# A change to a kernel

A Trainium2 kernel in Tile for eight cores. Each change is traced through the code before it is run; then its result is given, and at the end why.

## The inputs

From the reference program:

~~~python
D_MODEL = 2048
BATCH = 1
SEQ = 256
DEPTH = 1
CHUNK = 64
HEAD_DIM = 64
SWA_HEADS = (D_MODEL // 2) // HEAD_DIM
SWA_KV_HEADS = 2
SWA_GROUP = SWA_HEADS // SWA_KV_HEADS
WINDOW = 128
WINDOW_CHUNKS = WINDOW // CHUNK
BAND = WINDOW_CHUNKS * CHUNK
SB_HEADS = (D_MODEL // 2) // HEAD_DIM
SB_BLOCK = 128
NUM_BUCKETS = 32
MAX_DISTANCE = 128
W_QA = SWA_HEADS * HEAD_DIM
W_KVA = SWA_KV_HEADS * HEAD_DIM
W_SB = SB_HEADS * HEAD_DIM
MIX_WIDTH = W_QA + W_SB
IN_WIDTH = W_QA + 2 * W_KVA + 3 * W_SB
SPLITS = (W_QA, W_QA + W_KVA, W_QA + 2 * W_KVA, W_QA + 2 * W_KVA + W_SB, W_QA + 2 * W_KVA + 2 * W_SB)
D_FF = -(-8 * D_MODEL // (3 * 256)) * 256
N_MOD = 6
EPS = 1e-6
kernel_name = "hybrid_swa_sink_stickbreak_adaln_block"
_drawn_inputs = setup_float32
def setup_float32(seed: int = 0) -> dict:
    key = jax.random.key(0)
    ks = jax.random.split(key, 20)
    f32 = jnp.float32
    nrm = lambda k, shape, s: jax.random.normal(k, shape, f32) * s
    return {
        "x": nrm(ks[0], (BATCH, SEQ, D_MODEL), 1.0),
        "c": nrm(ks[1], (BATCH, D_MODEL), 1.0),
        "w_ada": nrm(ks[2], (DEPTH, D_MODEL, N_MOD * D_MODEL), 0.5 * D_MODEL ** -0.5),
        "b_ada": nrm(ks[3], (DEPTH, N_MOD * D_MODEL), 0.01),
        "g_mix": 1.0 + nrm(ks[4], (DEPTH, D_MODEL), 0.02),
        "w_in": nrm(ks[5], (DEPTH, D_MODEL, IN_WIDTH), D_MODEL ** -0.5),
        "b_in": nrm(ks[6], (DEPTH, IN_WIDTH), 0.02),
        "rel_bias": nrm(ks[7], (NUM_BUCKETS, SWA_HEADS), 0.5),
        "sinks": nrm(ks[8], (DEPTH, SWA_HEADS), 1.0),
        "g_out_a": 1.0 + nrm(ks[9], (DEPTH, W_QA), 0.02),
        "g_out_b": 1.0 + nrm(ks[10], (DEPTH, W_SB), 0.02),
        "w_o": nrm(ks[11], (DEPTH, MIX_WIDTH, D_MODEL), MIX_WIDTH ** -0.5),
        "b_o": nrm(ks[12], (DEPTH, D_MODEL), 0.02),
        "g_ffn": 1.0 + nrm(ks[13], (DEPTH, D_MODEL), 0.02),
        "w_gate": nrm(ks[14], (DEPTH, D_MODEL, D_FF), D_MODEL ** -0.5),
        "w_up": nrm(ks[15], (DEPTH, D_MODEL, D_FF), D_MODEL ** -0.5),
        "w_down": nrm(ks[16], (DEPTH, D_FF, D_MODEL), D_FF ** -0.5),
        "g_final": 1.0 + nrm(ks[17], (D_MODEL,), 0.02),
    }
def setup_float32(seed=0):
    import zlib
    import numpy as np
    out = dict(_drawn_inputs(seed))
    spreads = {}
    factors = {'b_ada': 3.798,
     'g_mix': 8.0,
     'b_in': 3.714,
     'sinks': 8.0,
     'g_out_a': 8.0,
     'g_out_b': 8.0,
     'b_o': 8.0,
     'g_ffn': 8.0,
     'g_final': 2.838}
    for name, (base, spread) in spreads.items():
        noise = np.random.default_rng([zlib.crc32(name.encode()), seed]).standard_normal(out[name].shape)
        drawn = base * np.exp(spread * noise) if base else spread * noise
        out[name] = __import__('jax').numpy.asarray(drawn.astype(out[name].dtype))
    for name, factor in factors.items():
        out[name] = (out[name] * factor).astype(out[name].dtype)
    return out
def setup_inputs():
    return {k: jnp.asarray(v).astype(jnp.bfloat16) for k, v in setup_float32(0).items()}
~~~

## The kernel

This version passes the check below.

~~~python
import math
import numpy as np
import ml_dtypes
import concourse.bass as bass
from concourse import mybir
BF = mybir.dt.bfloat16
F32 = mybir.dt.float32
F16 = mybir.dt.float16
AF = mybir.ActivationFunctionType
OP = mybir.AluOpType
AX = mybir.AxisListType
ALL = ("core_a", "core_b", "hbm")
EPS = 1e-6
def input_shard_spec():
    return {
        "x": (None, None, ALL),
        "g_mix": (None, ALL),
        "w_in": (None, ALL, None),
        "rel_bias": (None, ALL),
        "sinks": (None, ALL),
        "g_out_a": (None, ALL),
        "g_out_b": (None, ALL),
        "w_o": (None, None, ALL),
        "b_o": (None, ALL),
        "g_ffn": (None, ALL),
        "w_gate": (None, None, ALL),
        "w_up": (None, None, ALL),
        "w_down": (None, ALL, None),
        "g_final": (ALL,),
    }
def t5_bucket(rel):
    n = np.abs(rel)
    nf = np.maximum(n, 1).astype(np.float32)
    scale = np.float32(math.log(128 / 8))
    large = 8 + (np.log(nf / np.float32(8)) / scale * np.float32(8)).astype(np.int32)
    large = np.minimum(large, 15)
    return (rel > 0).astype(np.int32) * 16 + np.where(n < 8, n, large)
def bucket_rows():
    rel = np.arange(320) - 191
    er = np.zeros((32, 320))
    bucket = t5_bucket(rel)
    ok = (rel >= -127) & (rel <= 127)
    er[bucket[ok], np.arange(320)[ok]] = 1
    return er.astype(ml_dtypes.bfloat16)
def kernel(tc, ins, outs):
    nc = tc.nc
    G = [list(range(8))]
    groups = nc.inline_tensor(np.eye(2).astype(np.float32), name="groups")
    edram = nc.inline_tensor(bucket_rows(), name="buckets")
    ET = mybir.EngineType
    from contextlib import ExitStack
    with ExitStack() as es:
        es.enter_context(tc.manual_schedule())
        sb = es.enter_context(tc.sbuf_pool(name="sb", bufs=1))
        pp = es.enter_context(tc.psum_pool(name="pp", bufs=8))
        dr = es.enter_context(tc.tile_pool(name="dr", bufs=1, space=bass.MemoryType.DRAM))
        sb4 = es.enter_context(tc.sbuf_pool(name="sb4", bufs=5))
        sbs = es.enter_context(tc.sbuf_pool(name="sbs", bufs=3))
        def T(shape, dt, name):
            return sb.tile(shape, dt, name=name)
        def TB(shape, dt, name):
            return sb4.tile(shape, dt, name=name, tag="big")
        def TS(shape, dt, name, tag):
            return sbs.tile(shape, dt, name=name, tag=tag)
        def bank(dt=F32):
            n = 512 if dt == F32 else 1024
            return pp.tile([128, n], dt, name="ps", tag="ps")
        def mm(out, lhsT, rhs, start, stop):
            nc.tensor.matmul(out, lhsT, rhs, start=start, stop=stop, skip_group_check=True)
        ident_t = T([128, 128], BF, "ident")
        ident = ident_t[:]
        flip = T([128, 128], BF, "flip")
        negtri16 = T([128, 128], F16, "negtri16")
        mneg = T([128, 128], BF, "mneg")
        zsel = T([128, 136], BF, "zsel")
        warm = T([128, 512], BF, "warm")
        onesb = warm[:, 0:128]
        er = T([32, 320], BF, "er")
        x_own = T([128, 2, 256], BF, "x_own")
        ccol = T([128, 16], BF, "ccol")
        ada1 = [TB([128, 4, 2, 256], BF, f"ada1{q}") for q in range(4)]
        sbw = es.enter_context(tc.sbuf_pool(name="sbw", bufs=1))
        w_in = sbw.tile([128, 2, 4352], BF, name="w_in", tag="wA")
        ada2 = sbw.tile([128, 16, 3, 256], BF, name="ada2", tag="wbig")
        adag = T([128, 16, 256], BF, "adag")
        w_o = T([128, 16, 256], BF, "w_o")
        rows1 = T([14, 128], BF, "rows1")
        rows2 = T([9, 128], BF, "rows2")
        vrow = T([1, 192], BF, "vrow")
        relb = T([32, 2], BF, "relb")
        sink = T([128, 2], BF, "sink")
        st1_r = T([128, 8, 2], F32, "st1_r")
        rkv = T([128, 8, 256], F16, "rkv")
        rqa = T([128, 8, 256], F16, "rqa")
        rqs = T([128, 8, 256], F16, "rqs")
        rks = T([128, 8, 256], F16, "rks")
        rvs = T([128, 8, 256], F16, "rvs")
        og = [T([128, 8, 260], BF, f"og{t}") for t in range(2)]
        yg = [T([128, 8, 260], BF, f"yg{t}") for t in range(2)]
        x1r = [T([128, 256], BF, f"x1r{t}") for t in range(2)]
        gr = T([128, 256], BF, "gr")
        gt2a = rkv[:].bitcast(BF)
        rk_part = rkv[:, 0:2, :].rearrange("p r f -> p (r f)")
        rk_all = rkv[:, 2:4, :].rearrange("p r f -> p (r f)")
        gt2r = T([128, 256], BF, "gt2r")
        rD0 = rks[:].bitcast(BF).rearrange("p r f -> p (r f)")
        rD1 = rvs[:].bitcast(BF)
        fin = [rqa[:].bitcast(BF), rqs[:].bitcast(BF)]
        recvs = [r[:] for r in (st1_r, rkv, rqa, rqs, rks, rvs, *og, *yg, *x1r, gr, gt2r)]
        NR = len(recvs)
        cc = es.enter_context(tc.collective(replica_groups=G, shared_outs=recvs, sems=NR + 28))
        sem_iter = iter(cc.sems)
        def bcast(dst, src, **kw):
            sem = next(sem_iter)
            inc = cc.remote_dma_broadcast_einops(dst, src, remote_sem=sem, **kw)
            cc.wait_inc(sem, inc, acquire=[dst])
        def gather(dst, src):
            bcast(dst, src, repeat="R p f -> S p R f")
        def gather_bits(dst, src):
            sem = next(sem_iter)
            I32 = mybir.dt.int32
            inc = cc.remote_dma_broadcast_einops(dst.bitcast(I32), src.bitcast(I32), remote_sem=sem, repeat="R p f -> S p R f")
            cc.wait_inc(sem, inc, acquire=[dst])
        def a2a_tok(dst, src, pat):
            bcast(dst, src, rearrange=pat, sizes={"S": 8})
        winv = ins["w_in"][0].rearrange("(b p) c -> p b c", p=128)
        nc.sync.dma_start(out=w_in[:, 0, 1280:2304], in_=winv[:, 0, 1280:2304])
        spid = nc.sync.partition_id()
        gpid = nc.gpsimd.partition_id()
        nc.scalar.dma_start(out=x_own[:], in_=ins["x"][0].rearrange("(t p) d -> p t d", p=128))
        nc.scalar.dma_start(out=ccol[:], in_=ins["c"][0].rearrange("(p k) -> p k", p=128))
        nc.scalar.dma_start(out=relb[:], in_=ins["rel_bias"][:, :])
        nc.scalar.dma_start(out=er[:], in_=edram[:, :])
        nc.scalar.preload_act_table_set("natural_log_exp_and_others")
        nc.vector.memset(warm[:], 1.0)
        wps = bank()
        def warm_up(n):
            for i in range(n):
                mm(wps[:], warm[:, 0:128], warm[:], True, True)
        warm_up(8)
        qaZ = T([128, 2, 256], F16, "qaZ")
        qsZ = T([128, 2, 256], F16, "qsZ")
        nc.vector.memset(qaZ[:], 0.0)
        nc.vector.memset(qsZ[:], 0.0)
        pn = T([128, 2, 2, 256], F16, "pn")
        nc.vector.memset(pn[:, 1, :, 0:64], 0.0)
        onesf = T([128, 128], F32, "onesf")
        nc.vector.memset(onesf[:], 1.0)
        nhalf = T([128, 2], F32, "nhalf")
        nc.vector.memset(nhalf[:], -0.5)
        for z in (ident_t, flip, negtri16, mneg, zsel):
            nc.vector.memset(z[:], 0.0)
        epsc = T([128, 1], F32, "epsc")
        nc.vector.memset(epsc[:], EPS)
        st1 = T([128, 2], F32, "st1")
        for t in range(2):
            junk = TS([128, 256], F32, f"junkx{t}", "junk")
            nc.vector.scalar_tensor_tensor(out=junk[:], in0=x_own[:, t, :], scalar=1.0, in1=x_own[:, t, :], op0=OP.mult, op1=OP.mult, accum_out=st1[:, t:t + 1])
        cact = T([128, 16], F16, "cact")
        ce = T([128, 16], F32, "ce")
        nc.scalar.activation(out=ce[:], in_=ccol[:], func=AF.Exp, scale=-1.0)
        nc.vector.tensor_scalar(ce[:], ce[:], 1.0, None, OP.add)
        nc.vector.reciprocal(out=ce[:], in_=ce[:])
        nc.vector.tensor_tensor(out=cact[:], in0=ce[:], in1=ccol[:], op=OP.mult)
        cactf = T([128, 16], F32, "cactf")
        nc.vector.tensor_tensor(out=cactf[:], in0=ce[:], in1=ccol[:], op=OP.mult)
        ones16 = T([128, 128], F16, "ones16")
        nc.vector.memset(ones16[:], 1.0)
        hist = []
        depth = [4]
        SYNC = mybir.DependencyInfo(mybir.DependencyClass.Sync, mybir.DependencyReason.DATA)
        def ld(out, in_):
            i = nc.sync.dma_start(out=out, in_=in_)
            if len(hist) >= depth[0]:
                tc.add_manual_dep(i.ins, hist[-depth[0]].ins.name, SYNC, reason="prefetch depth")
            hist.append(i)
        adav = ins["w_ada"][0].rearrange("(p k) (j c) -> p k j c", p=128, j=6)
        for q in range(4):
            for j in range(2):
                ld(ada1[q][:, :, j, :], adav[:, 4 * q:4 * q + 4, j, bass.ds(spid * 256, 256)])
        trow = T([1, 320, 2], BF, "trow")
        for h in range(2):
            ps = bank()
            mm(ps[0:1, 0:320], relb[:, h:h + 1], er[:], True, True)
            nc.vector.tensor_copy(out=trow[:, :, h], in_=ps[0:1, 0:320])
        warm_up(3)
        skew = dr.tile([640], BF, name="skew")
        nc.sync.dma_start(out=skew[:].rearrange("(p f) -> p f", p=1), in_=trow[:].rearrange("p u h -> p (u h)"))
        for lo, hi in ((1280, 2304), (2304, 3328), (1024, 1280), (0, 1024), (3328, 4352)):
            if hi - lo > 256:
                for b in range(2):
                    if lo != 1280 or b:
                        ld(w_in[:, b, lo:hi], winv[:, b, lo:hi])
            else:
                ld(w_in[:, :, lo:hi], winv[:, :, lo:hi])
                bsk = T([128, 192, 2], BF, "bsk")
                nc.sync.dma_start(out=bsk[:].rearrange("p k h -> p (k h)"), in_=bass.AP(skew[:].tensor, skew[:].offset, [[2, 128], [1, 384]]))
        def ld_ada2(j):
            for q in range(4):
                ld(ada2[:, 4 * q:4 * q + 4, j, :], adav[:, 4 * q:4 * q + 4, 2 + j, bass.ds(spid * 256, 256)])
        def r2(ap):
            return ap.rearrange("o (b p) -> (o b) p", p=128)
        gq = nc.gpsimd
        badv = ins["b_ada"][0].rearrange("(j c) -> j c", j=6)
        gq.dma_start(out=rows1[0:2, :], in_=r2(ins["g_mix"][:, :]))
        for b in range(2):
            gq.dma_start(out=rows1[2 + 6 * b:8 + 6 * b, :], in_=badv[:, bass.ds(gpid * 256 + 128 * b, 128)])
        gather(st1_r[:], st1[:])
        def select(tile, step, base, mult, op, fill):
            nc.gpsimd.affine_select(out=tile[:], in_=tile[:], pattern=[[step, 128]], compare_op=op, fill=fill, base=base, channel_multiplier=mult)
        select(ident_t, -1, 0, 1, OP.not_equal, 1.0)
        select(negtri16, 1, 0, -1, OP.is_ge, -1.0)
        select(mneg, 1, -1, -1, OP.is_ge, -30000.0)
        select(flip, 1, -127, 1, OP.not_equal, 1.0)
        kv = gpid // 4
        mine = T([128, 2], F32, "mine")
        gq.dma_start(out=mine[:], in_=groups[bass.ds(kv, 1), :].to_broadcast([128, 2]))
        bq = ins["b_in"][0]
        b3 = bq[1280:4352].rearrange("(j c) -> j c", j=3)
        gq.dma_start(out=rows2[0:3, :], in_=b3[:, bass.ds(gpid * 128, 128)])
        gq.dma_start(out=rows2[3:4, :], in_=ins["b_in"][:, bass.ds(gpid * 128, 128)])
        gq.dma_start(out=rows2[4:5, 0:64], in_=ins["b_in"][:, bass.ds(kv * 64 + 1024, 64)])
        gq.dma_start(out=rows2[4:5, 64:128], in_=ins["b_in"][:, bass.ds(kv * 64 + 1024, 64)])
        gq.dma_start(out=vrow[:, 0:64], in_=ins["b_in"][:, bass.ds(kv * 64 + 1152, 64)])
        gq.dma_start(out=vrow[:, 64:192], in_=ins["b_in"][:, bass.ds(gpid * 128 + 3328, 128)])
        gq.dma_start(out=rows2[5:6, :], in_=ins["g_out_a"][:, :])
        gq.dma_start(out=rows2[6:7, :], in_=ins["g_out_b"][:, :])
        gq.dma_start(out=rows2[7:9, :], in_=r2(ins["g_ffn"][:, :]))
        gq.dma_start(out=sink[:], in_=ins["sinks"][:, :].to_broadcast([128, 2]))
        bo_row = T([1, 256], BF, "bo_row")
        gq.dma_start(out=bo_row[:], in_=ins["b_o"][:, :])
        gsend = T([128, 256], BF, "gsend")
        gt2 = T([128, 256], BF, "gt2")
        grow = T([128, 256], BF, "grow")
        nc.vector.memset(grow[:], 0.0)
        gq.dma_start(out=grow[0:1, :], in_=ins["b_ada"][:, bass.ds(gpid * 256 + 5 * 2048, 256)])
        def late_small():
            gq.dma_start(out=gsend[:], in_=ins["g_final"][:].unsqueeze(0).to_broadcast([128, 256]))
        def cast(src, dt, name):
            t = T([128, 128], dt, name)
            nc.vector.tensor_copy(out=t[:], in_=src)
            return t
        ident16 = cast(ident, F16, "ident16")
        negones16 = T([128, 128], F16, "negones16")
        nc.vector.memset(negones16[:], -1.0)
        identf = cast(ident, F32, "identf")
        fold = T([128, 2, 16], F32, "fold")
        nc.vector.tensor_reduce(out=fold[:, 0, :], in_=ident.rearrange("p (g e) -> p g e", e=8), axis=AX.X, op=OP.add)
        nc.vector.tensor_reduce(out=fold[:, 1, :], in_=ident.rearrange("p (r a) -> p a r", a=16), axis=AX.X, op=OP.add)
        maf = T([128, 128], F32, "maf")
        nc.vector.tensor_copy(out=maf[:].rearrange("p (g e) -> p g e", e=8), in_=fold[:, 0, :].unsqueeze(2).to_broadcast([128, 16, 8]))
        nc.vector.tensor_copy(out=zsel[:, 7:135:8], in_=fold[:, 1, :])
        fold16 = T([128, 16], F16, "fold16")
        nc.vector.tensor_copy(out=fold16[:], in_=fold[:, 1, :])
        def rstd_of(ssq, n, name, w):
            ms = T([128, w], F32, name + "_ms")
            r = T([128, w], F32, name + "_r")
            nc.vector.tensor_scalar(ms[:], ssq, 1.0 / n, EPS, OP.mult, OP.add)
            nc.gpsimd.tensor_tensor(out=r[:], in0=ms[:], in1=nhalf[:, 0:w], op=OP.pow)
            return r
        def rstd_act(ssq, n, name, w):
            r = T([128, w], F32, name + "_r")
            nc.scalar.activation(out=r[:], in_=ssq, func=AF.Ln, scale=1.0 / n, bias=epsc[:, 0:1])
            nc.scalar.activation(out=r[:], in_=r[:], func=AF.Exp, scale=-0.5)
            return r
        def bcast_cols(r, name):
            d = TS([128, 2, 128], BF, name + "_d", "junk")
            nc.vector.tensor_scalar(d[:, 0, :], identf[:], r[:, 0:1], None, OP.mult)
            nc.vector.scalar_tensor_tensor(out=d[:, 1, :], in0=identf[:], scalar=r[:, 0:1], in1=d[:, 0, :], op0=OP.mult, op1=OP.subtract)
            ps = bank()
            for i in range(2):
                mm(ps[:, 0:128], onesb, d[:, i, :], i == 0, i == 1)
            o = T([128, 128], F32, name + "_b")
            nc.scalar.copy(out=o[:], in_=ps[:, 0:128])
            return o
        ssx = T([128, 2], F32, "ssx")
        nc.vector.tensor_reduce(out=ssx[:], in_=st1_r[:].rearrange("p r s -> p s r"), axis=AX.X, op=OP.add)
        rx = rstd_act(ssx[:], 2048, "rx", 2)
        xn = T([128, 2, 256], F16, "xn")
        for t in range(2):
            nc.vector.tensor_scalar(xn[:, t, :], x_own[:, t, :], rx[:, t:t + 1], None, OP.mult)
        mp1 = bank()
        def mod1(q, j):
            for b in range(2):
                for k in range(4 * q, 4 * q + 4):
                    mm(mp1[:, 2 * j + b:2 * j + b + 1], ada1[q][:, k - 4 * q, j, 128 * b:128 * b + 128], cact[:, k:k + 1], q == 0 and j == 0 and b == 0 and k == 0, k == 15)
        for q in range(2):
            for j in range(2):
                mod1(q, j)
                warm_up(1)
        xnp = bank(F16)
        for t in range(2):
            for b in range(2):
                nc.tensor.transpose(xnp[:, b * 256 + t * 128:b * 256 + t * 128 + 128], xn[:, t, b * 128:b * 128 + 128], ident16[:])
        c1p = bank(BF)
        nc.tensor.transpose(c1p[:, 0:14], rows1[:], ident[0:14, 0:14])
        cv1 = T([128, 14], F32, "cv1")
        nc.vector.tensor_copy(out=cv1[:], in_=c1p[:, 0:14])
        for q in range(2, 4):
            for j in range(2):
                mod1(q, j)
                warm_up(1 if q + j < 4 else 4)
        sh1 = T([128, 2], F32, "sh1")
        A1 = T([128, 2], F32, "A1")
        bad = cv1[:, 2:14].rearrange("p (b j) -> p j b", j=6)
        nc.vector.tensor_tensor(out=sh1[:], in0=mp1[:, 0:2], in1=bad[:, 0, :], op=OP.add)
        nc.vector.tensor_tensor(out=A1[:], in0=mp1[:, 2:4], in1=bad[:, 1, :], op=OP.add)
        nc.vector.scalar_tensor_tensor(out=A1[:], in0=A1[:], scalar=1.0, in1=cv1[:, 0:2], op0=OP.add, op1=OP.mult)
        hT = T([128, 2, 256], F16, "hT")
        for b in range(2):
            nc.vector.tensor_scalar(hT[:, b, :], xnp[:, b * 256:b * 256 + 256], A1[:, b:b + 1], sh1[:, b:b + 1], OP.mult, OP.add)
        bm = T([128, 2, 192], BF, "bm")
        for h in range(2):
            nc.gpsimd.tensor_copy(out=bm[:, h, :], in_=bsk[:, :, h])
        nc.gpsimd.memset(bm[0:64, :, 0:64], -1e30)
        nc.gpsimd.memset(bm[64:128, :, 128:192], -1e30)
        ev = [0]
        def evac(out, in_):
            ev[0] += 1
            if ev[0] % 2 == 1:
                return nc.vector.tensor_copy(out=out, in_=in_)
            return nc.scalar.copy(out=out, in_=in_)
        PROJ = {"qa": 0, "qs": 1280, "ks": 2304, "vs": 3328}
        PDST = {"qa": rqa, "qs": rqs, "ks": rks, "vs": rvs}
        stile = {}
        def proj(nm, parts=range(4)):
            base = PROJ[nm]
            if nm not in stile:
                stile[nm] = TB([128, 8, 256], F16, "s" + nm)
            s = stile[nm]
            for i in parts:
                ps = bank()
                for u in range(2):
                    for b in range(2):
                        c0 = base + 128 * (2 * i + u)
                        mm(ps[:, 256 * u:256 * u + 256], w_in[:, b, c0:c0 + 128], hT[:, b, :], u == 0 and b == 0, b == 1)
                last = evac(s[:, 2 * i:2 * i + 2, :].rearrange("p s f -> p (s f)"), ps[:])
            if i == 3:
                bcast(PDST[nm][:], s[:], rearrange="R p S f -> S p R f")
            return last
        def mod_mm(src, ps=None, ks=range(16)):
            first = ps is None
            if first:
                ps = bank()
            for b in range(2):
                for k in ks:
                    mm(ps[:, b:b + 1], src[:, k, 128 * b:128 * b + 128], cact[:, k:k + 1], first and b == 0 and k == 0, k == 15)
            return ps
        def mod_add(ps, j, name):
            o = T([128, 2], F32, name)
            nc.vector.tensor_tensor(out=o[:], in0=ps[:, 0:2], in1=bad[:, j, :], op=OP.add)
            return o
        def mod_col(src, j, name):
            return mod_add(mod_mm(src), j, name)
        def mod_rows(src, j, name, out, acc=None):
            ps = mod_mm(src, acc)
            yield
            col = mod_add(ps, j, name + "_c")
            d = TS([128, 2, 128], out.dtype, name + "_d", "junk")
            for b in range(2):
                nc.gpsimd.tensor_scalar(d[:, b, :], ident, col[:, b:b + 1], None, OP.mult)
            yield
            ps = bank()
            mm(ps[:, 0:256], onesb, d[:].rearrange("p w f -> p (w f)"), True, True)
            nc.scalar.copy(out=out, in_=ps[:, 0:256])
            yield
        def psum_sum(lhsT, r, ps):
            for R in range(8):
                mm(ps[:, 0:256], lhsT, r[:, R, :], R == 0, R == 7)
        def tree(r):
            for n in (4, 2, 1):
                last = nc.vector.tensor_tensor(out=r[:, 0:n, :], in0=r[:, 0:n, :], in1=r[:, n:2 * n, :], op=OP.add)
            return last
        def zero_padded_q(dst, r, col, act):
            ps = bank()
            psum_sum(ident, r, ps)
            if act:
                for h in range(2):
                    p = slice(64 * h, 64 * h + 64)
                    nc.scalar.activation(out=dst[p, h, :], in_=ps[p, 0:256], func=AF.Identity, bias=q8[p, col // 3:col // 3 + 1], scale=0.125)
            else:
                for c in (slice(0, 128), slice(128, 256)):
                    for h in range(2):
                        p = slice(64 * h, 64 * h + 64)
                        nc.vector.tensor_scalar(dst[p, h, c], ps[p, c], cv2[p, col:col + 1], 0.125, OP.add, OP.mult)
        def logits(t):
            nb = t + 1
            z = bank()
            for h in range(2):
                for kb in range(nb):
                    o = (h * nb + kb) * 128
                    mm(z[:, o:o + 128], ksT[:, 128 * kb:128 * kb + 128], qsZ[:, h, 128 * t:128 * t + 128], h == 0 and kb == 0, kb < t)
                    if kb == t:
                        mm(z[:, o:o + 128], ident, mneg[:], False, True)
            az.append(T([128, 256 * nb], F32, f"az{t}"))
            zs.append(z)
        def log_abs(t):
            e, z, n = az[t], zs[t], 256 * (t + 1)
            nc.scalar.activation(out=e[:], in_=z[:, 0:n], func=AF.Abs)
        def log_soft(t):
            e = az[t]
            nc.scalar.activation(out=e[:], in_=e[:], func=AF.Exp, scale=-1.0)
            nc.scalar.activation(out=e[:], in_=e[:], func=AF.Ln, bias=1.0)
        def softplus(t):
            for _ in softplus_parts(t):
                pass
        def softplus_parts(t):
            n = 256 * (t + 1)
            w = T([128, n], F16, f"sp{t}")
            nc.vector.scalar_tensor_tensor(out=w[:], in0=zs[t][:, 0:n], scalar=0.0, in1=az[t][:], op0=OP.max, op1=OP.add)
            yield
            u = T([128, n], F16, f"ls{t}")
            nc.vector.scalar_tensor_tensor(out=u[:], in0=zs[t][:, 0:n], scalar=0.0, in1=az[t][:], op0=OP.min, op1=OP.subtract)
            sp.append(w)
            ls.append(u)
            yield
        def stick(t):
            nb = t + 1
            n = 256 * nb
            spv = sp[t][:].rearrange("p (h b f) -> p h b f", h=2, b=nb)
            ps = bank()
            mm(ps[:, 0:n], ident16[:], ls[t][:], True, False)
            for h in range(2):
                for kb in range(nb):
                    o = (h * nb + kb) * 128
                    mm(ps[:, o:o + 128], negtri16[:], spv[:, h, kb, :], False, kb == t)
                    if kb < t:
                        mm(ps[:, o:o + 128], negones16[:], spv[:, h, t, :], False, True)
            a = T([128, n], F16, f"a{t}")
            nc.scalar.activation(out=a[:], in_=ps[:, 0:n], func=AF.Exp)
            at[t] = a[:].rearrange("p (h b f) -> p h b f", h=2, b=nb)
        def win_logits(t):
            nk, k0, c0 = WIN[t]
            lp = lps[t] = bank()
            for h in range(2):
                o = lp[:, 256 * h:256 * h + nk]
                mm(o, qaZ[:, h, 128 * t:128 * t + 128], kkT[:, k0:k0 + nk], h == 0, False)
            for h in range(2):
                mm(lp[:, 256 * h:256 * h + nk], flip[:], bm[:, h, c0:192], False, True)
        def win_soft(t):
            nk, k0, c0 = WIN[t]
            lv = lps[t][:].rearrange("p (h k) -> p h k", h=2)[:, :, 0:nk]
            mx = T([128, 2], F32, f"mx{t}")
            nc.vector.tensor_reduce(out=mx[:], in_=lv, axis=AX.X, op=OP.max)
            nm = T([128, 2], F32, f"nm{t}")
            nc.vector.scalar_tensor_tensor(out=nm[:], in0=mx[:], scalar=-1.0, in1=negsink[:], op0=OP.mult, op1=OP.min)
            yield
            den = T([128, 2], F32, f"den{t}")
            es_ = T([128, 2], F32, f"es{t}")
            pf = T([128, 2, 192], F16, f"pf{t}")
            for h in range(2):
                nc.scalar.activation(out=pf[:, h, 0:nk], in_=lv[:, h, :], func=AF.Exp, bias=nm[:, h:h + 1], accum_out=den[:, h:h + 1])
            sd = T([128, 2], F32, f"sd{t}")
            nc.vector.tensor_tensor(out=sd[:], in0=sinkf[:], in1=nm[:], op=OP.add)
            nc.scalar.activation(out=es_[:], in_=sd[:], func=AF.Exp)
            soft[t] = (den, es_, pf)
            yield
        def normalize(t):
            nk, k0, c0 = WIN[t]
            den, es_, pf = soft[t]
            rd = T([128, 2], F32, f"rd{t}")
            nc.vector.tensor_tensor(out=rd[:], in0=den[:], in1=es_[:], op=OP.add)
            nc.vector.reciprocal(out=rd[:], in_=rd[:])
            nc.vector.tensor_scalar(pn[:, t, 0, k0:k0 + nk], pf[:, 0, 0:nk], rd[:, 0:1], None, OP.mult)
            nc.vector.tensor_scalar(pn[:, t, 1, k0:k0 + nk], pf[:, 1, 0:nk], rd[:, 1:2], None, OP.mult)
        def v_sum(tt):
            ps = vps[tt] = bank()
            for h in range(2):
                mm(ps[:, 0:64], rk_all[:, 256 * h + 128 * tt:256 * h + 128 * tt + 128], selv[:, h, :], h == 0, False)
            for R in range(8):
                mm(ps[:, 64:192], rvs[:, R, 128 * tt:128 * tt + 128], ident, False, False)
            mm(ps[:, 0:192], onesb[0:1, :], vrow[:], False, True)
        def v_copy(tt):
            vv[tt] = T([128, 192], F16, f"vv{tt}")
            nc.scalar.copy(out=vv[tt][:], in_=vps[tt][:, 0:192])
        def probs_t(t):
            nb = t + 1
            tp = bank(F16)
            for h in range(2):
                for kb in range(nb):
                    o = (h * nb + kb) * 128
                    nc.tensor.transpose(tp[:, o:o + 128], pn[:, t, h, 128 * kb:128 * kb + 128], ident16[:])
            pT = T([128, 2, nb, 128], F16, f"pT{t}")
            nc.vector.tensor_copy(out=pT[:].rearrange("p h b f -> p (h b f)"), in_=tp[:, 0:256 * nb])
            return pT
        def attn_v(t, w1, w0):
            nb = t + 1
            ps = [bank(), bank()]
            for which, v, w in ((1, vsl, w1), (0, val, w0)):
                for h in range(2):
                    for kb in range(nb):
                        mm(ps[which][64 * h:64 * h + 64, 0:128], v(kb, h), w[:, h, kb, :], kb == 0, kb == nb - 1)
            sq = sqs[t] = T([128, 256], BF, f"sq{t}")
            nc.scalar.activation(out=sq[:, 128:256], in_=ps[1][:, 0:128], func=AF.Square)
            nc.scalar.activation(out=sq[:, 0:128], in_=ps[0][:, 0:128], func=AF.Square)
            nc.scalar.mul(out=osend[t][:, 128:256], in_=ps[1][:, 0:128], mul=cv2[:, 6:7])
            nc.vector.tensor_scalar(osend[t][:, 0:128], ps[0][:, 0:128], cv2[:, 5:6], None, OP.mult)
        def o_send(t):
            stp = lps[t][:, 510:512]
            for w in (1, 0):
                mm(stp[:, w:w + 1], sqs[t][:, 128 * w:128 * w + 128], onesb[:, 0:1], False, True)
            i = nc.vector.tensor_copy(out=osend[t][:, 256:260].bitcast(F32), in_=stp)
            gather_bits(og[t][:], osend[t][:])
            return i
        az, zs, ls, sp = [], [], [], []
        at = [None, None]
        soft = [None, None]
        WIN = ((128, 0, 64), (192, 64, 0))
        lps = [None, None]
        vps = [None, None]
        vv = [None, None]
        osend = [T([128, 260], BF, f"osend{t}") for t in range(2)]
        sqs = {}
        vsl = lambda kb, h: vv[kb][:, 64 + 64 * h:128 + 64 * h]
        val = lambda kb, h: vv[kb][:, 0:64]
        negsink = T([128, 2], F32, "negsink")
        sinkf = T([128, 2], F32, "sinkf")
        gt1 = T([128, 256], F16, "gt1")
        proj("qs")
        proj("ks", (0, 1))
        wkv = T([128, 2, 2, 128], BF, "wkv")
        for j in range(2):
            nc.vector.tensor_copy(out=wkv[:, :, :, 64 * j:64 * j + 64], in_=w_in[:, :, 1024 + 128 * j:1152 + 128 * j].rearrange("p b (h c) -> p b h c", h=2))
        proj("ks", (2, 3))
        kvs = T([128, 2, 256], F16, "kvs")
        ps = bank()
        for h in range(2):
            for b in range(2):
                mm(ps[:, 256 * h:256 * h + 256], wkv[:, b, h, :], hT[:, b, :], h == 0 and b == 0, b == 1)
        evac(kvs[:, 0, :], ps[:, 0:256])
        gate_kv = evac(kvs[:, 1, :], ps[:, 256:512])
        a2a_tok(rk_part, kvs[:].rearrange("p h t -> p (h t)"), "R (S a) f -> S (R a) f")
        c2p = bank(BF)
        nc.tensor.transpose(c2p[:, 0:9], rows2[:], ident[0:9, 0:9])
        cv2 = T([128, 9], F32, "cv2")
        nc.vector.tensor_copy(out=cv2[:], in_=c2p[:, 0:9])
        q8 = T([128, 2], F32, "q8")
        for i in range(2):
            nc.vector.tensor_scalar(q8[:, i:i + 1], cv2[:, 3 * i:3 * i + 1], 0.125, None, OP.mult)
        nc.vector.tensor_scalar(negsink[:], sink[:], -1.0, None, OP.mult)
        nc.vector.tensor_copy(out=sinkf[:], in_=sink[:])
        selk = T([128, 2, 2, 64], F16, "selk")
        selv = T([128, 2, 64], BF, "selv")
        for h in range(2):
            nc.vector.tensor_scalar(selk[:, h, :, :], ident[:, 0:64].unsqueeze(1).to_broadcast([128, 2, 64]), mine[:, h:h + 1], None, OP.mult)
            nc.vector.tensor_scalar(selv[:, h, :], ident[:, 64:128], mine[:, h:h + 1], None, OP.mult)
        gate_qa = proj("qa")
        zero_padded_q(qsZ, rqs, 0, True)
        ps = bank()
        mm(ps[0:16, :], fold16[:], rk_part, True, True)
        kv_own = T([16, 512], F16, "kv_own")
        gate_own = tree(rks)
        nc.vector.tensor_copy(out=kv_own[:], in_=ps[0:16, :])
        bcast(rk_all, kv_own[:], repeat="R a f -> S (R a) f")
        ksT = T([128, 256], F16, "ksT")
        nc.scalar.activation(out=ksT[:], in_=rks[:, 0, :], func=AF.Identity, bias=cv2[:, 1:2])
        proj("vs", (0, 1))
        logits(0)
        gate_vs = proj("vs", (2, 3))
        log_abs(0)
        log_soft(0)
        ps = bank()
        for h in range(2):
            mm(ps[:, 0:256], selk[:, h, :, :].rearrange("p g c -> p (g c)"), rk_all[:, 256 * h:256 * h + 256], h == 0, h == 1)
        kkT = T([128, 256], F16, "kkT")
        nc.vector.tensor_scalar(kkT[:], ps[:, 0:256], cv2[:, 4:5], None, OP.add)
        logits(1)
        log_abs(1)
        log_soft(1)
        zero_padded_q(qaZ, rqa, 3, False)
        depth[0] = 4
        after_vs = len(hist)
        ld_ada2(0)
        tc.add_manual_dep(hist[after_vs].ins, gate_kv.ins.name, SYNC, reason="exchanges first")
        tc.add_manual_dep(hist[after_vs + 1].ins, gate_own.ins.name, SYNC, reason="exchanges first")
        wov = ins["w_o"][0].rearrange("(k p) c -> p k c", p=128)
        for q in range(4):
            ld(w_o[:, 4 * q:4 * q + 4, :], wov[:, 4 * q:4 * q + 4, :])
        tc.add_manual_dep(hist[after_vs + 3].ins, gate_vs.ins.name, SYNC, reason="exchanges first")
        win_logits(0)
        win_logits(1)
        warm_up(1)
        soft0 = win_soft(0)
        next(soft0)
        softplus(0)
        next(soft0)
        sp1 = softplus_parts(1)
        next(sp1)
        v_sum(0)
        v_copy(0)
        v_sum(1)
        v_copy(1)
        stick(0)
        normalize(0)
        soft1 = win_soft(1)
        next(soft1)
        pT0 = probs_t(0)
        next(sp1)
        next(soft1)
        warm_up(2)
        attn_v(0, at[0], pT0)
        stick(1)
        send0 = o_send(0)
        warm_up(2)
        gt1_fill = mod_rows(ada2[:, :, 0, :], 2, "gt1", gt1[:], lps[0][:, 508:510])
        next(gt1_fill)
        normalize(1)
        next(gt1_fill)
        pT1 = probs_t(1)
        warm_up(2)
        attn_v(1, at[1], pT1)
        send1 = o_send(1)
        gated = len(hist)
        ld_ada2(2)
        ld_ada2(1)
        tc.add_manual_dep(hist[gated + 5].ins, send1.ins.name, SYNC, reason="exchanges first")
        tc.add_manual_dep(hist[gated + 3].ins, send0.ins.name, SYNC, reason="exchanges first")
        ysend = [T([128, 260], BF, f"ysend{t}") for t in range(2)]
        for b in range(2):
            nc.gpsimd.memset(ysend[0][:, 129 * b + 128:129 * b + 129], 0.0)
        x1t, wps_o = [], []
        def wo_mm(t, lo, hi):
            if lo == 0:
                wps_o.append((bank(), bank()))
            for i in range(lo, hi):
                w, R = divmod(i, 8)
                mm(wps_o[t][w][:, 0:256], og[t][:, R, 128 * w:128 * w + 128], w_o[:, i, :], R == 0, R == 7)
        ros = []
        def wo_stats(t):
            so = T([128, 2], F32, f"so{t}")
            nc.vector.tensor_reduce(out=so[:], in_=og[t][:, :, 256:260].bitcast(F32).rearrange("p r s -> p s r"), axis=AX.X, op=OP.add)
            ros.append(rstd_act(so[:], 1024, f"ro{t}", 2))
        def wo_evac(t):
            wp, ro = wps_o[t], ros[t]
            ta = TS([128, 256], F16, f"ta{t}", "junk")
            nc.vector.scalar_tensor_tensor(out=ta[:], in0=wp[0][:, 0:256], scalar=ro[:, 0:1], in1=gt1[:], op0=OP.mult, op1=OP.mult)
            nc.vector.tensor_tensor(out=ta[:], in0=ta[:], in1=xb[:, t, :], op=OP.add)
            tb = TS([128, 256], F16, f"tb{t}", "junk")
            nc.vector.scalar_tensor_tensor(out=tb[:], in0=wp[1][:, 0:256], scalar=ro[:, 1:2], in1=gt1[:], op0=OP.mult, op1=OP.mult)
            x1 = T([128, 256], BF, f"x1_{t}")
            nc.vector.tensor_tensor(out=x1[:], in0=ta[:], in1=tb[:], op=OP.add)
            jk = TS([128, 256], F32, f"jq{t}", "junk")
            nc.scalar.activation(out=jk[:], in_=x1[:], func=AF.Square, accum_out=ysend[t][:, 258:260].bitcast(F32))
            x1t.append(x1)
        def y_scale(t):
            x1 = x1t[t]
            tp = bank(BF)
            for b in range(2):
                nc.tensor.transpose(tp[:, 128 * b:128 * b + 128], x1[:, 128 * b:128 * b + 128], ident)
            nc.vector.tensor_scalar(ysend[t][:, 0:128], tp[:, 0:128], A2[:, 0:1], None, OP.mult)
            i = nc.vector.tensor_scalar(ysend[t][:, 129:257], tp[:, 128:256], A2[:, 1:2], None, OP.mult)
            return i
        wo_mm(0, 0, 4)
        next(gt1_fill)
        wo_stats(0)
        xb = TB([128, 2, 256], F16, "xb")
        gbo = T([128, 256], F16, "gbo")
        bop = bank()
        mm(bop[:, 0:256], onesb[0:1, :], bo_row[:], True, True)
        nc.vector.tensor_tensor(out=gbo[:], in0=gt1[:], in1=bop[:, 0:256], op=OP.mult)
        for t in range(2):
            nc.vector.tensor_tensor(out=xb[:, t, :], in0=gbo[:], in1=x_own[:, t, :], op=OP.add)
        wo_mm(0, 4, 16)
        a2p = mod_mm(ada2[:, :, 2, :])
        wo_evac(0)
        A2 = mod_add(a2p, 4, "A2")
        nc.vector.scalar_tensor_tensor(out=A2[:], in0=A2[:], scalar=1.0, in1=cv2[:, 7:9], op0=OP.add, op1=OP.mult)
        wo_stats(1)
        wo_mm(1, 0, 5)
        y0 = y_scale(0)
        gather_bits(yg[0][:], ysend[0][:])
        wo_mm(1, 5, 16)
        sh2p = mod_mm(ada2[:, :, 1, :], None, range(12))
        wo_evac(1)
        y_scale(1)
        mod_mm(ada2[:, :, 1, :], sh2p, range(12, 16))
        y1 = nc.vector.tensor_tensor(out=ysend[1][:, 0:258].rearrange("p (b f) -> p b f", b=2)[:, :, 128], in0=sh2p[:, 0:2], in1=bad[:, 3, :], op=OP.add)
        gather_bits(yg[1][:], ysend[1][:])
        warm_up(5)
        gv = ins["w_gate"][0].rearrange("(k p) c -> p k c", p=128)
        uv = ins["w_up"][0].rearrange("(k p) c -> p k c", p=128)
        wgu = []
        first_gu = len(hist)
        for c, (lo, n, tag, kq) in enumerate(((0, 256, "wA", 4), (256, 448, "wB", 2))):
            wc = sbw.tile([128, 16, 2 * n], BF, name=f"wgu{c}", tag=tag)
            for q in range(16 // kq):
                if c and q == 3:
                    for a in range(4):
                        ld(adag[:, 4 * a:4 * a + 4, :], adav[:, 4 * a:4 * a + 4, 5, bass.ds(spid * 256, 256)])
                for v, o in ((gv, 0), (uv, n)):
                    ld(wc[:, kq * q:kq * q + kq, o:o + n], v[:, kq * q:kq * q + kq, lo:lo + n])
            wgu.append(wc)
            depth[0] = 4
        tc.add_manual_dep(hist[first_gu + 1].ins, y0.ins.name, SYNC, reason="exchanges first")
        tc.add_manual_dep(hist[first_gu + 3].ins, y1.ins.name, SYNC, reason="exchanges first")
        wrem = sbw.tile([128, 16, 128], BF, name="wrem", tag="wrem")
        def wgu_block(k, j, g):
            if j < 2:
                return wgu[0][:, k, 256 * g + 128 * j:256 * g + 128 * j + 128]
            if j < 5:
                return wgu[1][:, k, 448 * g + 128 * (j - 2):448 * g + 128 * (j - 2) + 128]
            return wrem[:, k, :]
        wd = sbw.tile([128, 6, 2048], BF, name="wd", tag="wbig")
        dv = ins["w_down"][0]
        depth[0] = 4
        for lo, n in ((0, 1024), (1024, 1024)):
            for j in range(6):
                P = 128 if j < 5 else 64
                ld(wd[0:P, j, lo:lo + n], dv[128 * j:128 * j + P, lo:lo + n])
        nc.scalar.preload_act_table_set("silu_and_others")
        bias = T([128, 6, 2], F32, "bias")
        fT = [T([128, 6, 128], BF, f"fT{t}") for t in range(2)]
        for t in range(2):
            nc.gpsimd.memset(fT[t][64:128, 5, :], 0.0)
        gub = {}
        def gu_mm(t, j, ks):
            w = 128 + t
            if (t, j) not in gub:
                gub[t, j] = bank()
            ps = gub[t, j]
            for g in range(2 if j < 5 else 1):
                for k in ks:
                    mm(ps[:, 256 * g:256 * g + w], wgu_block(k, j, g), yg[t][:, k // 2, 129 * (k % 2):129 * (k % 2) + w], g == 0 and k == 0, k == 15)
        def token_scale(t):
            sy = T([128, 1], F32, f"sy{t}")
            nc.vector.tensor_reduce(out=sy[:], in_=yg[t][:, :, 258:260].bitcast(F32).rearrange("p r s -> p s r"), axis=AX.X, op=OP.add)
            return bcast_cols(rstd_of(sy[:], 2048, f"rf{t}", 1), f"rs{t}")
        pend = []
        def gu_flush(n):
            while len(pend) > n:
                t, j, P, gu = pend.pop(0)
                nc.vector.scalar_tensor_tensor(out=fT[t][0:P, j, :], in0=gu[0:P, 1, :], scalar=bias[0:P, j, 1:2], in1=gu[0:P, 0, :], op0=OP.add, op1=OP.mult)
        def gu_evac(t, j):
            ps = gub[t, j]
            if t == 1:
                if j < 5:
                    nc.scalar.copy(out=bias[:, j, :], in_=ps[:].rearrange("p (g f) -> p g f", g=2)[:, :, 128])
                else:
                    nc.scalar.copy(out=bias[:, j, 0:1], in_=ps[:, 128:129])
                    nc.scalar.copy(out=bias[0:64, j, 1:2], in_=ps[64:128, 128:129])
            r = rs[t]
            gu = TS([128, 2, 128], F32, f"gu{t}{j}", "gu")
            if j < 5:
                P = 128
                nc.vector.tensor_tensor(out=gu[:], in0=ps[:].rearrange("p (g f) -> p g f", g=2)[:, :, 0:128], in1=r[:].unsqueeze(1).to_broadcast([128, 2, 128]), op=OP.mult)
            else:
                P = 64
                nc.vector.tensor_tensor(out=gu[0:64, 0, :], in0=ps[0:64, 0:128], in1=r[0:64, :], op=OP.mult)
                nc.vector.tensor_tensor(out=gu[0:64, 1, :], in0=ps[64:128, 0:128], in1=r[64:128, :], op=OP.mult)
            nc.scalar.activation(out=gu[0:P, 0, :], in_=gu[0:P, 0, :], func=AF.Silu, bias=bias[0:P, j, 0:1])
            pend.append((t, j, P, gu))
            gu_flush(1)
        rs = [None, None]
        def c0(t, q):
            for j in (0, 1):
                gu_mm(t, j, range(4 * q, 4 * q + 4))
        c0(0, 0)
        c0(1, 0)
        c0(0, 1)
        rs[0] = token_scale(0)
        c0(1, 1)
        c0(0, 2)
        rs[1] = token_scale(1)
        c0(1, 2)
        for j in (0, 1):
            for t in (1, 0):
                gu_mm(t, j, range(12, 16))
            for t in (1, 0):
                gu_evac(t, j)
        nc.gpsimd.memset(wd[64:128, 5, :], 0.0)
        for q in range(8):
            for g in range(2):
                nc.gpsimd.tensor_copy(out=wrem[:, 2 * q:2 * q + 2, 64 * g:64 * g + 64], in_=wgu[1][:, 2 * q:2 * q + 2, 448 * g + 384:448 * g + 448])
        gacc = T([128, 256], F32, "gacc")
        gacc16 = T([128, 256], F16, "gacc16")
        for k in range(16):
            o = gacc16 if k == 15 else gacc
            nc.vector.scalar_tensor_tensor(out=o[:], in0=adag[:, k, :], scalar=cactf[:, k:k + 1], in1=gacc[:] if k else grow[:], op0=OP.mult, op1=OP.add)
        for q in range(6):
            for t in (1, 0):
                for j in range(2, 6):
                    gu_mm(t, j, (2 * q, 2 * q + 1))
        gps = gub[0, 5][:, 256:512]
        mm(gps, ones16[:], gacc16[:], False, True)
        nc.scalar.copy(out=gt2[:], in_=gps)
        late_small()
        for t in (1, 0):
            for j in range(2, 6):
                gu_mm(t, j, range(12, 16))
                gu_evac(t, j)
        gu_flush(0)
        nc.scalar.preload_act_table_set("natural_log_exp_and_others")
        pD = {t: TB([128, 2048], BF, f"pD{t}") for t in (1, 0)}
        def down(t, n, pieces, mid=None):
            w = 512 // pieces
            for u in range(pieces):
                c = slice(512 * n + w * u, 512 * n + w * u + w)
                ps = bank()
                for j in range(6):
                    mm(ps[:, 0:w], fT[t][:, j, :], wd[:, j, c], j == 0, j == 5)
                    if mid and u == 0 and j == 1:
                        mid()
                if t == 0:
                    nc.vector.tensor_tensor(out=pD[t][:, c], in0=ps[:, 0:w], in1=gt2a.rearrange("p r f -> p (r f)")[:, c], op=OP.mult)
                else:
                    nc.scalar.copy(out=pD[t][:, c], in_=ps[:, 0:w])
        sem1, incs = next(sem_iter), []
        def d_send(t, lo=0, hi=2048):
            if t == 1:
                for o in range(lo // 256, hi // 256):
                    incs.append(cc.remote_dma_broadcast_einops(
                        rD1[o::8], pD[t][:, 256 * o:256 * o + 256], remote_sem=sem1,
                        rearrange="R (S a) f -> S a R f", sizes={"S": 8},
                    ))
                if hi == 2048:
                    cc.wait_inc(sem1, sum(incs), acquire=[rD1])
            else:
                c = slice(lo, hi)
                a2a_tok(rD0[:, c], pD[t][:, c], "R (S a) f -> S (R a) f")
        def d_stat(t, xs):
            jk = TS([128, 256], F32, f"jk{t}", "junk")
            s2 = T([128, 1], F32, f"s2_{t}")
            nc.scalar.activation(out=jk[:], in_=xs, func=AF.Square, accum_out=s2[:])
            x2 = T([128, 256], F32, f"x2_{t}")
            (nc.gpsimd if t else nc.vector).tensor_tensor(out=x2[:], in0=xs, in1=gr[:], op=OP.mult)
            return x2, s2
        def d_sum_pe():
            ps = bank()
            mm(ps[:, 0:256], ident, x1r[0][:], True, False)
            for o in range(8):
                mm(ps[:, 0:256], zsel[:, 7 - o:135 - o], rD0[:, 256 * o:256 * o + 256], False, o == 7)
            return ps[:, 0:256]
        def d_sum_dve():
            a = T([128, 4, 256], F16, "dsum")
            nc.vector.tensor_tensor(out=a[:], in0=rD1[:, 0:4, :], in1=rD1[:, 4:8, :], op=OP.add)
            yield
            nc.vector.tensor_tensor(out=a[:, 0:2, :], in0=a[:, 0:2, :], in1=a[:, 2:4, :], op=OP.add)
            nc.vector.tensor_tensor(out=a[:, 0, :], in0=a[:, 0, :], in1=a[:, 1, :], op=OP.add)
            yield
            xt = T([128, 256], F32, "xt1")
            nc.vector.tensor_tensor(out=xt[:], in0=a[:, 0, :], in1=gt2r[:], op=OP.mult)
            nc.vector.tensor_tensor(out=xt[:], in0=xt[:], in1=x1r[1][:], op=OP.add)
            yield xt[:]
        def d_rstd(t, s2):
            ps = bank()
            mm(ps[:, 0:1], maf[:], s2[:], True, True)
            return rstd_act(ps[:, 0:1], 2048, f"r2_{t}", 1)
        def out_rows(t):
            return outs[0][0][128 * t:128 * t + 128, :].rearrange("(S a) (o f) -> (a o) S f", S=8, o=8)
        gt2x = T([128, 256], BF, "gt2x")
        i = nc.gpsimd.tensor_copy(out=gt2x[:], in_=gt2[:])
        tc.add_manual_dep(i.ins, hist[-4].ins.name, SYNC, reason="weights first")
        gather(gt2a, gt2x[:])
        a2a_tok(gt2r[:], gt2x[:], "R (S a) f -> S (a R) f")
        for u in range(2):
            a2a_tok(x1r[u][:], x1t[u][:], "R (S a) f -> S (a R) f")
        a2a_tok(gr[:], gsend[:], "R (S a) f -> S (a R) f")
        for n in range(4):
            down(1, n, 2 if n == 3 else 1)
            d_send(1, 512 * n, 512 * n + 512)
        ds = d_sum_dve()
        next(ds)
        next(ds)
        x2, s2 = d_stat(1, next(ds))
        one = {}
        def rstd_one():
            one["r"] = d_rstd(1, s2)
        down(0, 0, 1)
        d_send(0, 0, 512)
        down(0, 1, 1)
        d_send(0, 512, 1024)
        down(0, 2, 1)
        d_send(0, 1024, 1536)
        down(0, 3, 2, rstd_one)
        fo1 = T([128, 256], BF, "fo1")
        nc.scalar.mul(out=fo1[:], in_=x2[:], mul=one["r"][:, 0:1])
        quarter = [slice(32 * u, 32 * u + 32) for u in range(4)]
        gather(fin[1][quarter[0]], fo1[quarter[0]])
        d_send(0, 1536, 1792)
        d_send(0, 1792, 2048)
        for p in quarter[1:]:
            gather(fin[1][p], fo1[p])
        for p in quarter:
            nc.sync.dma_start(out=out_rows(1)[p], in_=fin[1][p])
        x2, s2 = d_stat(0, d_sum_pe())
        r = d_rstd(0, s2)
        fo0 = T([128, 256], BF, "fo0")
        nc.scalar.mul(out=fo0[:, 0:128], in_=x2[:, 0:128], mul=r[:, 0:1])
        nc.vector.tensor_scalar(fo0[:, 128:256], x2[:, 128:256], r[:, 0:1], None, OP.mult)
        pieces = [slice(0, 16), slice(16, 32), *quarter[1:]]
        for p in pieces:
            gather(fin[0][p], fo0[p])
        for u, p in enumerate(pieces):
            (nc.scalar, nc.sync)[u % 2].dma_start(out=out_rows(0)[p], in_=fin[0][p])
~~~

## The check

Each version is built for the chip and then run in the instruction-level simulator with its race detector on. The run must end, and the outputs must be finite and agree with the reference within bounds. A version can fail by a data race, a semaphore race, a deadlock, NaN or inf, wrong values, a read of memory that it has not written, or a refusal by the build. The simulator fills memory that was never written with NaN and refuses most reads of bytes that still belong to an earlier tile. Tile gives a tile its slot at its first write; tiles of one tag take their slots in the order in which the code first writes them, while other ready work may be reordered; a deadlock over slots is found when the kernel is built.

## Change 1, to the kernel above

~~~diff
--- before.py
+++ after.py
@@ -26,7 +26,6 @@
         "w_gate": (None, None, ALL),
         "w_up": (None, None, ALL),
         "w_down": (None, ALL, None),
-        "g_final": (ALL,),
     }
 def t5_bucket(rel):
     n = np.abs(rel)
@@ -106,7 +105,7 @@
         rD0 = rks[:].bitcast(BF).rearrange("p r f -> p (r f)")
         rD1 = rvs[:].bitcast(BF)
         fin = [rqa[:].bitcast(BF), rqs[:].bitcast(BF)]
-        recvs = [r[:] for r in (st1_r, rkv, rqa, rqs, rks, rvs, *og, *yg, *x1r, gr, gt2r)]
+        recvs = [r[:] for r in (st1_r, rkv, rqa, rqs, rks, rvs, *og, *yg, *x1r, gt2r)]
         NR = len(recvs)
         cc = es.enter_context(tc.collective(replica_groups=G, shared_outs=recvs, sems=NR + 28))
         sem_iter = iter(cc.sems)
@@ -229,13 +228,13 @@
         gq.dma_start(out=sink[:], in_=ins["sinks"][:, :].to_broadcast([128, 2]))
         bo_row = T([1, 256], BF, "bo_row")
         gq.dma_start(out=bo_row[:], in_=ins["b_o"][:, :])
-        gsend = T([128, 256], BF, "gsend")
         gt2 = T([128, 256], BF, "gt2")
         grow = T([128, 256], BF, "grow")
         nc.vector.memset(grow[:], 0.0)
         gq.dma_start(out=grow[0:1, :], in_=ins["b_ada"][:, bass.ds(gpid * 256 + 5 * 2048, 256)])
-        def late_small():
-            gq.dma_start(out=gsend[:], in_=ins["g_final"][:].unsqueeze(0).to_broadcast([128, 256]))
+        grow8 = T([8, 256], BF, "grow8")
+        gq.dma_start(out=grow8[:], in_=ins["g_final"][:].rearrange("(o f) -> o f", o=8))
+        sel8 = T([8, 16, 8], BF, "sel8")
         def cast(src, dt, name):
             t = T([128, 128], dt, name)
             nc.vector.tensor_copy(out=t[:], in_=src)
@@ -243,6 +242,7 @@
         ident16 = cast(ident, F16, "ident16")
         negones16 = T([128, 128], F16, "negones16")
         nc.vector.memset(negones16[:], -1.0)
+        nc.vector.tensor_copy(out=sel8[:], in_=ident[0:8, 0:8].unsqueeze(1).to_broadcast([8, 16, 8]))
         identf = cast(ident, F32, "identf")
         fold = T([128, 2, 16], F32, "fold")
         nc.vector.tensor_reduce(out=fold[:, 0, :], in_=ident.rearrange("p (g e) -> p g e", e=8), axis=AX.X, op=OP.add)
@@ -676,7 +676,11 @@
         mod_mm(ada2[:, :, 1, :], sh2p, range(12, 16))
         y1 = nc.vector.tensor_tensor(out=ysend[1][:, 0:258].rearrange("p (b f) -> p b f", b=2)[:, :, 128], in0=sh2p[:, 0:2], in1=bad[:, 3, :], op=OP.add)
         gather_bits(yg[1][:], ysend[1][:])
-        warm_up(5)
+        warm_up(2)
+        ps = bank()
+        mm(ps[:, 0:256], sel8[:].rearrange("p a o -> p (a o)"), grow8[:], True, True)
+        nc.scalar.copy(out=gr[:], in_=ps[:, 0:256])
+        warm_up(2)
         gv = ins["w_gate"][0].rearrange("(k p) c -> p k c", p=128)
         uv = ins["w_up"][0].rearrange("(k p) c -> p k c", p=128)
         wgu = []
@@ -783,7 +787,6 @@
         gps = gub[0, 5][:, 256:512]
         mm(gps, ones16[:], gacc16[:], False, True)
         nc.scalar.copy(out=gt2[:], in_=gps)
-        late_small()
         for t in (1, 0):
             for j in range(2, 6):
                 gu_mm(t, j, range(12, 16))
@@ -854,7 +857,6 @@
         a2a_tok(gt2r[:], gt2x[:], "R (S a) f -> S (a R) f")
         for u in range(2):
             a2a_tok(x1r[u][:], x1t[u][:], "R (S a) f -> S (a R) f")
-        a2a_tok(gr[:], gsend[:], "R (S a) f -> S (a R) f")
         for n in range(4):
             down(1, n, 2 if n == 3 else 1)
             d_send(1, 512 * n, 512 * n + 512)
~~~

### Trace

1. The hunks in order.
   - The spec drops `"g_final": (ALL,)`.
   - `recvs` drops `gr`, so `NR` and `sems=NR + 28` shrink by one.
   - `gsend` and `late_small` go. `grow8` [8,256] BF is filled by a gpsimd DMA, and `sel8` [8,16,8] BF is declared.
   - `sel8` is written by a VectorE copy from `ident`.
   - After `gather_bits(yg[1]...)`, `warm_up(5)` becomes `warm_up(2)`, one `bank()`, one matmul, one ScalarE copy into `gr`, and `warm_up(2)`.
   - The call `late_small()` goes.
   - The call `a2a_tok(gr[:], gsend[:], ...)` goes.

2. Does each core hold all of `g_final`? `c`, `w_ada` and `b_ada` have no spec entry, and the kernel slices `b_ada` by `gpid * 256 + 5 * 2048`, so an absent entry means the whole tensor. `g_final` is therefore 2048 long, and `rearrange("(o f) -> o f", o=8)` gives [8,256], the shape of `grow8`. The only other reader was `late_small`, now gone. A shape mismatch is excluded.

3. Does the new `gr` hold what the old one held? The old pattern `"R (S a) f -> S (a R) f"` has 16 values of a and puts core R's 256 columns at partition 8a+R; every row of `gsend` was alike. So old gr[8a+R, f] = g_final[256R+f]. In the new form, sel8[k,a,o] = ident[k,o] and column 8a+o of the flattened stationary operand is one only at k=o. The product is gr[8a+o, f] = grow8[o, f] = g_final[256o+f].
   - Partition 0: a=0, o=0, columns 0..255.
   - Partition 61: a=7, o=5, columns 1280..1535.
   - Partition 127: a=15, o=7, columns 1792..2047.

   The consumer layout, `"(S a) (o f) -> (a o) S f"` in `out_rows`, also has o innermost in the partition. Each sum has one nonzero bf16 term, so fp32 accumulation and the cast back to BF are exact. Values agree.

4. Who writes the sources before the first read? `ident` is zeroed by `nc.vector.memset(z[:], 0.0)` and completed by `select(ident_t, ...)` on gpsimd, earlier than the `sel8` copy. `ident16 = cast(ident, ...)` just ahead on VectorE already needs the same select, so no new cross-engine cycle appears. The copy reads [8,8] broadcast to [8,16,8] and writes all 128 columns of 8 partitions. `grow8` is filled whole by its DMA. The matmul reads exactly K=8 partitions of both. Tile places the semaphores for these local accesses. No unwritten byte is read.

5. Are the operands legal? Stationary [8,128] and moving [8,256] are both BF at partition 0, with output [128,256] F32 in one bank: 1024 of 2048 bytes. ScalarE may read PSUM and write SBUF. `start=True` clears bits only in the bank written, as the Trainium skill's PSUM page describes, and the bank is a fresh tile, so no open group shares it. Legal.

6. Can the extra `bank()` deadlock the eight slots? `wps` lives from the start to the last `warm_up`, still the second `warm_up(2)`. Of the earlier banks, `lps` ends with `o_send` and the `gt1` modulation add. `wps_o[1]` ends in `wo_evac(1)`, the transpose bank in `y_scale(1)`, and `sh2p` in `y1`. All those readers precede the new matmul in program order. Thus only `wps` must stay live, and its later matmuls do not need the new tile to be released. The new bank's reader is the ScalarE copy issued immediately. Its inputs are ready and it depends on nothing later, so the slot returns. The subsequent `gub` banks begin after both. The four opening `gub` banks plus one from `bcast_cols` fit, then eight are held by j=2..5 after j=0,1 are evacuated. No cycle.

7. Does the ScalarE copy meet the wrong table? It sits after the second `wo_evac` and before `preload_act_table_set("silu_and_others")`. The Trainium skill's ScalarE page says copy is filler in every set. Closed.

8. Does the semaphore supply hold? Remaining `next(sem_iter)` takes: stats 1; projections 4; kv 2; og 2; yg 2; `gt2a`, `gt2r` and two `x1r` 4; `d_send(0)` 5; `sem1` 1; `fin[1]` 4; `fin[0]` 5. The total is 30. `recvs` now has 13 entries, so 41 semaphores exist. All cores run the same text, so the shifted assignment is shifted alike everywhere. No wait is left for the deleted exchange.

9. Did the deleted exchange order anything else between cores? Its `wait_inc` acquired only `gr`. The risky reuse is remote writes into `rD1` (over `rvs`), `rD0` (over `rks`), `gt2a` (over `rkv`) and `fin` (over `rqa`, `rqs`). A receiver's old reads of these lie in `v_sum`, `tree`/`ksT`, the kv selection and `zero_padded_q`, all needed before its `osend` and hence its `og` and `yg` sends. A sender reaches the late sends only after reading `yg` from every core, through `fT` or `gt2`. That chain never used `gr`. The reuse stays ordered.

10. Is `gr` itself raced? It is now a plain SBUF tile with one local writer. Readers are `d_stat(1)` on gpsimd and `d_stat(0)` on VectorE, both later and tracked. With `gr` out of `recvs`, no remote core writes it. On gpsimd both inputs are SBUF (`xt1`, `gr`), so no PSUM access arises there.

11. Does the space hold? `gsend` frees 512 bytes; `grow8` costs 512 and `sel8` 256: +256 per partition. Taking the largest tile per tag, padded to 32 bytes:
    - tiles through `w_o`, without the big tags: 20400
    - small rows and `st1_r`, rkv..rvs: 21504
    - og, yg, x1r, gr, gt2r: 18688
    - big tag: 5*4096 = 20480
    - sbw: 17408+24576+28672+4096 = 74752
    - junk and gu: 6144
    - remaining `T` tiles: about 48992

    The sum is about 210960, and 211216 after the change, against 208 KiB = 212992. The remaining gap of about 1.7 KiB exceeds the growth, though it is narrow.

12. Removing the late gpsimd DMA leaves `gt2x` with its dependency on `hist[-4]`. The new DMA uses `gq` and is not in `hist`, so the indices `gated`, `first_gu` and `after_vs` are unmoved.

13. No fault was found. The riskiest new access is the matmul that builds `gr`, whose row order must match `out_rows`; `ident[0:8, 0:8].unsqueeze(1).to_broadcast([8, 16, 8])` closes it. Residual doubt is the narrow SBUF margin. The forecast is a pass.

Verdict before the run: it passes the check (chance of passing: 91 in 100).

### Result

The version passed the check.

## Why change 1 passed

A near version read memory that it had not written, or went out of bounds:

~~~text
concourse.bass_interp.WorkerFailure: Worker process crashed during simulation: 1 (exit code 1), 2 (exit code 1), 3 (exit code 1), 4 (exit code 1), 5 (exit code 1), 6 (exit code 1), 7 (exit code 1), 8 (exit code 1)
Worker 1 raised ValueError: gr_147: access pattern [[2048, 16], [1, 2048]] at element offset 0, with 2-byte elements, spans bytes [0, 4096) of each partition, counted from the tensor's first byte there, but the tensor's bytes there are [0, 512). On trn2 a run past the end does not wrap into the next partition: it lands on whatever is allocated after the tensor in the same one. Keep the access inside the tensor, or allocate one tensor that covers the whole range
[cut]
~~~

From that version to this one:

~~~diff
--- before.py
+++ after.py
@@ -233,4 +233,7 @@
         nc.vector.memset(grow[:], 0.0)
         gq.dma_start(out=grow[0:1, :], in_=ins["b_ada"][:, bass.ds(gpid * 256 + 5 * 2048, 256)])
+        grow8 = T([8, 256], BF, "grow8")
+        gq.dma_start(out=grow8[:], in_=ins["g_final"][:].rearrange("(o f) -> o f", o=8))
+        sel8 = T([8, 16, 8], BF, "sel8")
         def cast(src, dt, name):
             t = T([128, 128], dt, name)
@@ -240,4 +243,5 @@
         negones16 = T([128, 128], F16, "negones16")
         nc.vector.memset(negones16[:], -1.0)
+        nc.vector.tensor_copy(out=sel8[:], in_=ident[0:8, 0:8].unsqueeze(1).to_broadcast([8, 16, 8]))
         identf = cast(ident, F32, "identf")
         fold = T([128, 2, 16], F32, "fold")
@@ -673,5 +677,9 @@
         y1 = nc.vector.tensor_tensor(out=ysend[1][:, 0:258].rearrange("p (b f) -> p b f", b=2)[:, :, 128], in0=sh2p[:, 0:2], in1=bad[:, 3, :], op=OP.add)
         gather_bits(yg[1][:], ysend[1][:])
-        warm_up(5)
+        warm_up(2)
+        ps = bank()
+        mm(ps[:, 0:256], sel8[:].rearrange("p a o -> p (a o)"), grow8[:], True, True)
+        nc.scalar.copy(out=gr[:], in_=ps[:, 0:256])
+        warm_up(2)
         gv = ins["w_gate"][0].rearrange("(k p) c -> p k c", p=128)
         uv = ins["w_up"][0].rearrange("(k p) c -> p k c", p=128)
@@ -843,8 +851,7 @@
         def out_rows(t):
             return outs[0][0][128 * t:128 * t + 128, :].rearrange("(S a) (o f) -> (a o) S f", S=8, o=8)
-        ld(gr[:].rearrange("(a o) f -> a o f", o=8), ins["g_final"][:].rearrange("(o f) -> o f", o=8).unsqueeze(0).to_broadcast([16, 8, 256]))
         gt2x = T([128, 256], BF, "gt2x")
         i = nc.gpsimd.tensor_copy(out=gt2x[:], in_=gt2[:])
-        tc.add_manual_dep(i.ins, hist[-5].ins.name, SYNC, reason="weights first")
+        tc.add_manual_dep(i.ins, hist[-4].ins.name, SYNC, reason="weights first")
         gather(gt2a, gt2x[:])
         a2a_tok(gt2r[:], gt2x[:], "R (S a) f -> S (a R) f")
~~~

The easiest place to break was the row order of `gr` and the way its 128 partitions are reached. The consumer `out_rows` wants partition 8a+o to hold `g_final[256o+f]`. The passing version gets there with `sel8[:].rearrange("p a o -> p (a o)")` as the stationary operand: column 8a+o is one only at row o, so the product row 8a+o is `grow8` row o. All 128 partitions of `gr` are then written through dim 0 by `nc.scalar.copy(out=gr[:], in_=ps[:, 0:256])`, and each sum has a single nonzero bf16 term, so it is exact.

The near version wrote `gr` by one DMA, `ld(gr[:].rearrange("(a o) f -> a o f", o=8), ...)`. That splits the partition axis over two dims. The message shows the result: pattern `[[2048, 16], [1, 2048]]`, a later dim running 2048 elements, 4096 bytes, inside a partition where `gr` has 512. The rule comes from the message, and the Trainium skill's SBUF and DMA pages state it too: partitions come from dim 0 alone. The new lines give that replication to the matmul. The near version's `hist[-5]` became `hist[-4]` because its `ld` is gone from `hist`, so the dependency still names the same load.

The trace in hindsight. The forecast was right, and steps 3 to 5 decided it: row order, initialised sources, legal operands. Step 8 holds: its terms add to 1+4+2+2+2+4+5+1+4+5 = 30, `d_send(0)` is called for three 512-wide ranges and two 256-wide ones, five takes, and `fin[0]` has five pieces; `recvs` counts 6+2+2+2+1 = 13, which gives 13+28 = 41 semaphores. Step 11 says that sizes are padded to 32 bytes, but its 20400 takes `zsel` at 272 bytes where padding gives 288, so its totals are 16 bytes low, which the margin absorbs. Its "remaining `T` tiles: about 48992" is not itemised; the pass settles that the space suffices, not the figure. The pass also settles the slot question of step 6 and the ordering of step 9 in simulation; on a chip, not run.

To carry over. When a replicated SBUF tile replaces an exchanged one, check that every partition is reached through dim 0 of the destination and that its row order matches the consumer's output pattern.
